# A change to a kernel

A Trainium2 kernel in Tile. Each change is traced through the code before it is run; then its result is given, and at the end why.

## The inputs

From the reference program:

~~~python
D_MODEL = 1024
BATCH = 1
SEQ = 256
DEPTH = 2
GRID_W = 64
CTX_LEN = 256
EPS = 1e-6
N_MOD = 6
MIX_WIDTH = D_MODEL
SGU_DIM = MIX_WIDTH // 4
SGU_HEADS = 4
SGU_HEAD_DIM = SGU_DIM // SGU_HEADS
SGU_CHUNK = 128
S5_DIM = MIX_WIDTH // 4
S5_GROUP = 16
S5_GROUPS = S5_DIM // S5_GROUP
S5_STATE = 64
GLA_DIM = MIX_WIDTH - SGU_DIM - S5_DIM
GLA_HEADS = 8
GLA_DV = GLA_DIM // GLA_HEADS
GLA_DK = GLA_DV // 2
GLA_KEY_DIM = GLA_HEADS * GLA_DK
GLA_RANK = 16
GLA_GATE_TEMP = 16.0
GLA_CHUNK = 64
PEER_HEADS = 8
PEER_NKEYS = 128
PEER_EXPERTS = PEER_NKEYS * PEER_NKEYS
PEER_QDIM = 256
PEER_HALF = PEER_QDIM // 2
PEER_TOPK = 16
PEER_TOKEN_BLOCK = 128
IN_SPLITS = (SGU_DIM, SGU_DIM, S5_DIM, GLA_KEY_DIM, GLA_KEY_DIM, GLA_DIM, GLA_DIM, GLA_RANK, GLA_RANK)
IN_WIDTH = sum(IN_SPLITS)
kernel_name = 'hybrid_sgu_s5_gla_peer_flow_block'
~~~

The reference program's inputs, by name, type and shape:

~~~text
x: float32 [1, 256, 1024]
c: float32 [1, 1024]
ctx: float32 [1, 256, 1024]
c_ctx: float32 [1024]
w_mod: float32 [2, 1024, 6144]
b_mod: float32 [2, 6144]
norm1_g: float32 [2, 1024]
norm2_g: float32 [2, 1024]
w_in: float32 [2, 1024, 2336]
w_out: float32 [2, 1024, 1024]
sgu_w: float32 [2, 4, 128, 128]
sgu_b: float32 [2, 4, 128]
s5_lambda_re: float32 [2, 2, 16, 64]
s5_lambda_im: float32 [2, 2, 16, 64]
s5_b_re: float32 [2, 2, 16, 64, 16]
s5_b_im: float32 [2, 2, 16, 64, 16]
s5_c_re: float32 [2, 2, 16, 16, 64]
s5_c_im: float32 [2, 2, 16, 16, 64]
s5_log_step: float32 [2, 2, 16]
s5_d: float32 [2, 256]
s5_w_glu: float32 [2, 256, 512]
gla_w_gate: float32 [2, 2, 16, 256]
gla_b_gate: float32 [2, 2, 256]
gla_norm_g: float32 [2, 512]
peer_w_query: float32 [2, 1024, 2048]
peer_sub_keys: float32 [2, 2, 8, 128, 128]
peer_expert_u: float32 [2, 16384, 1024]
peer_expert_v: float32 [2, 16384, 1024]
final_norm_g: float32 [1024]
~~~

## The kernel

This version passes the check below. Parts that the changes do not touch are left out, as marked.

~~~python
import math
from contextlib import ExitStack
from itertools import chain
import concourse.bass as bass
import concourse.tile as tile
from concourse import mybir
from concourse._compat import with_exitstack
from concourse.masks import make_identity
F32 = mybir.dt.float32
F32R = mybir.dt.float32r
F16 = mybir.dt.float16
I32 = mybir.dt.int32
U32 = mybir.dt.uint32
AF = mybir.ActivationFunctionType
OP = mybir.AluOpType
# ... lines 16 to 18 left out
EPS = 1e-6
TRP = "bank"
TAG = {"prT": "pr", "prN": "pr", "sgp": "pr", "growp": "pr", "eu1": "pr", "opp": "pr", "zp": "pr", "trp": TRP, "modp": "mod", "modc": "mod"}
BANKS = {"pr": 4, "mod": 1, "bank": 3}
# ... lines 23 to 29 stand in the diff
KEEP = 4
TOGETHER = {0: 4, 1: 3}
SPILL = {0: 22, 1: 0}
AHEAD = 2
ERAW = 5
GPS = 4
# ... lines 36 to 42 stand in the diff
    return bass.AP(tensor=ap.tensor, offset=ap.offset + off, ap=[list(ap.ap[0])] + [list(d) for d in dims])
class Kernel:
    def __init__(self, tc, ins, out, dbg=None):
        self.tc, self.nc, self.i, self.out, self.dbg = tc, tc.nc, ins, out, dbg
    def after(self, *ins):
        es = ExitStack()
        for q in ins:
            es.enter_context(self.tc.issue_after(q.ins))
        return es
    def pool(self, name, side="left", **k):
        return self.tc.tile_pool(name=name, side=side, reuse_waits="tile", **{"bufs": 1, **k})
    def show(self, name, ap):
        if self.dbg is not None:
            self.dbg(self, name, ap)
    def split(self, hi, lo, src, lo_eng=None, hi_eng=None):
        nc = self.nc
# ... lines 59 to 69 stand in the diff
        sh = list(dst.shape)
        nc.gpsimd.tensor_tensor(dst, dst, self.neghalf[:, 0:1].to_broadcast(sh), op=OP.pow)
    def raw(self):
        return self.mix.tile([128, 1024], F32, name="raw", bufs=3)
    def load_w(self, src, lo_eng=None):
        nc, p = self.nc, self.mix
        out = []
        for z in range(2):
            raw = self.raw()
            self.last_w = nc.sync.dma_start(raw, src[:, 1024 * z:1024 * z + 1024])
            hi = p.tile([128, 4, 256], F32R, name="whi", bufs=3)
            lo = p.tile([128, 4, 256], F32R, name="wlo", bufs=3)
            self.split(hi, lo, raw.rearrange("p (c n) -> p c n", c=4), lo_eng=lo_eng or nc.gpsimd)
            out.append((hi, lo))
        return out
    def bank(self, shape, name="bank"):
        t = self.ps.tile([128, 512], F32, name=name, tag=TAG.get(name, "bank"), bufs=BANKS[TAG.get(name, "bank")])
        n = 1
        for s in shape[1:]:
            n *= s
        v = t[:shape[0], :n]
        if len(shape) == 3:
            v = v.rearrange("p (a b) -> p a b", b=shape[2])
        elif len(shape) == 4:
            v = v.rearrange("p (a b c) -> p a b c", b=shape[2], c=shape[3])
        return v
    def setup(self):
# ... lines 97 to 102 stand in the diff
        self.tiny = p.tile([128, 1, 1, 1], F16, name="tiny")
        nc.vector.memset(self.tiny, 2.0 ** -12)
        small = p.tile([128, 3], F32, name="small")
        self.neghalf, self.eps, self.one = (small[:, k:k + 1] for k in range(3))
# ... lines 107 to 112 left out
        for d, op in ((0, OP.is_ge), (1, OP.is_le)):
            m = p.tile([128, 64], I32, name=f"mask{d}")
            nc.vector.tensor_scalar(m, dif, 0, None, op0=op)
            self.mask.append(m)
        self.eye16 = p.tile([128, 16], F32, name="eye16")
        nc.vector.tensor_reduce(self.eye16, self.ident.rearrange("p (a b) -> p b a", b=16), axis=AX.X, op=OP.add)
# ... lines 119 to 124 left out
        idr = self.ident.rearrange("p (a b) -> p b a", b=32)
# ... lines 126 to 146 left out
    def mod_gen(self, l, blocks, load, bank, pool, whole=True):
# ... lines 148 to 174 left out
    def mod_row(self, l, s, ty, pool, bufs=2, bank=None, name="gaterow"):
        nc = self.nc
        row = pool.tile([128, 1024], F32, name=name, bufs=bufs)
# ... lines 178 to 184 left out
    def norm_T(self, l, which, xs, blocks, pool, nat=None, stats=None, apart=()):
# ... lines 186 to 189 left out
        pairs = sorted({b // 2 for b in blocks})
        xs = dict(xs)
        for pr in pairs:
            bs = [b for b in blocks if b // 2 == pr]
            st = pool.tile([128, 2, 2], F32, name="nstat", bufs=2)
# ... lines 195 to 326 left out
    def s5_weights(self, l, p, ins, bank, big, piece, done):
# ... lines 328 to 334 left out
        mag = piece("mag", 0, 0)
# ... lines 336 to 385 left out
        for _ in range(3):
# ... lines 387 to 390 left out
        def turns(cur):
            tt = wide("rt", [128, 2, 2, 8, 32])
            R = [piece("R", d, 0) for d in range(2)]
# ... lines 394 to 418 left out
        for d in range(2):
# ... lines 420 to 426 left out
            bk = [bb[:, z, js, :][:, :, None, :].to_broadcast([128, 8, 8, 16]) for z in range(2)]
            for z in range(2):
# ... lines 429 to 432 left out
                EW = piece("EW", d, z)
# ... lines 434 to 443 left out
        for d in range(2):
# ... lines 445 to 448 left out
            for z in range(2):
                tt = wide("ftt", [128, 8, 9, 16])
                f = piece("FK", d, z)
                cr = bc[:, 2, js, :][:, :, None, :].to_broadcast([128, 8, 9, 16])
                ci = bc[:, 3, js, :][:, :, None, :].to_broadcast([128, 8, 9, 16])
# ... lines 454 to 458 left out
                if z == 0:
                    v.tensor_tensor(fl, fl, tl, op=OP.subtract)
                else:
                    v.scalar_tensor_tensor(fl, fl, -1.0, tl, op0=OP.mult, op1=OP.subtract)
                fk.append(f)
                yield
            kb = bank([128, 2, 128], "kbp")
# ... lines 466 to 470 left out
            for z in range(2):
                done("FK", d, z, fk[z])
# ... lines 473 to 480 left out
            v.scalar_tensor_tensor(kp[:, q, 7, :], self.eye16, dv[:, q:q + 1], kp[:, q, 7, :], op0=OP.mult, op1=OP.add)
        nc.scalar.dma_start(self.kd[l].rearrange("h p x -> p h x"), kp.rearrange("p h t c -> p h (t c)"))
        if l > 0:
# ... lines 484 to 493 stand in the diff
        v = nc.vector
        EW, FK, R, mag = (self.s5w[k] for k in ("EW", "FK", "R", "mag"))
        G4 = lambda nm: self.row([128, 2, 512], nm)
        uT = G4("uT")
        for g, b in enumerate(self.proj_T(w, 0, 512)):
            nc.scalar.copy(uT[:, g].rearrange("p (s m) -> p s m", s=8), b.rearrange("p (m s) -> p s m", s=8))
# ... lines 500 to 505 left out
        v.tensor_copy(d0, mag[:, 0, 0].rearrange("p (d j) -> p d j", d=2)[:, :, :, None].to_broadcast([128, 2, 8, 64]))
# ... lines 507 to 512 left out
        for d in range(2):
            e = []
            for z in range(2):
                b = self.bank([128, 8, 64], f"eu{d}")
                for g in range(16):
                    rhs = u2[:, g, :] if d == 0 else view(u2[:, g, 32:33], [[-32, 2], [1, 32]])
                    hf = slice(64 * (g % 2), 64 * (g % 2) + 64)
                    mm = nc.tensor.matmul(b[hf, g // 2, :], EW[:, d, z, g // 2, hf], rhs, start=True, stop=True)
                e.append(b.rearrange("p j m -> p (j m)"))
            eu.append(e)
        yield mm
        for d in range(2):
            gs, ts = G4("gs"), G4("ts")
            e = eu[d]
            Rr = R[:, d, 0, 0].rearrange("p j m -> p (j m)")
            Ri = R[:, d, 0, 1].rearrange("p j m -> p (j m)")
# ... lines 529 to 532 left out
            for z, zz in ((0, zr), (1, zi)):
                if d == 0:
                    v.tensor_tensor_scan(ts[:, z], dd, zz, 0.0, op0=OP.mult, op1=OP.add)
                else:
                    r = lambda a: view(a[:, 511:512], [[-1, 512]])
                    v.tensor_tensor_scan(r(ts[:, z]), r(dd), r(zz), 0.0, op0=OP.mult, op1=OP.add)
# ... lines 539 to 541 left out
            Rr, Ri = R[:, d, 0, 0, :, src], R[:, d, 0, 1, :, src]
            for z in range(2):
                nc.gpsimd.memset(hin[:, z, d, :, zc:zc + 1], 0.0)
                v.tensor_tensor(t[0], g[z], Rr, op=OP.mult)
                v.tensor_tensor(t[1], g[1 - z], Ri, op=OP.mult)
# ... lines 547 to 559 stand in the diff
                for odd in range(2):
                    g = 8 * q + 2 * gg + odd
                    hf = slice(64 * odd, 64 * odd + 64)
                    for n, (d, z) in enumerate(((0, 0), (0, 1), (1, 0), (1, 1))):
                        if d == 0:
                            rhs = FK[hf, 0, z, g // 2, 1:9, :].rearrange("p k c -> p (k c)")
                        else:
                            rhs = view(FK[hf, 1, z, g // 2, 8, 0:1], [[-16, 8], [1, 16]])
                        nc.tensor.matmul(bb[odd][:, gg, :], hin[hf, z, d, g // 2, :], rhs, start=n == 0, stop=False)
                for odd in range(2):
                    g = 8 * q + 2 * gg + odd
                    mm = nc.tensor.matmul(bb[odd][:, gg, :], u2[:, g, :], D[:, g, :], start=False, stop=True)
            for odd in range(2):
                src = bb[odd].rearrange("p g (t c) -> p t g c", c=16)
                dst = view(gy[:, 0, 128 * q + 16 * odd:128 * q + 16 * odd + 1], [[256, 8], [32, 4], [1, 16]])
                for h in range(2):
                    nc.scalar.activation(dst[:, 4 * h:4 * h + 4], src[:, 4 * h:4 * h + 4], AF.Gelu_apprx_tanh)
            yield mm
        self.show("gy", gy)
        n = 512 - c_out
        gyT = G4("gyT")
        for q in range(2):
            b = self.bank([128, 8, 64], "gyp")
            for t in range(8):
                nc.tensor.transpose(b[:, t, :], gy[:, t, q * 128:(q + 1) * 128], self.ident[:64, :64])
            nc.scalar.copy(gyT[:, q, :].rearrange("p (n t) -> p t n", t=8), b)
        wg = G4("wglu")
        nc.sync.dma_start(wg, self.i["s5_w_glu"][l])
        for q in range(2):
            zz = []
            for m in (q, q + 2):
                b = self.bank([128, n], f"zp{m // 2}")
# ... lines 592 to 600 stand in the diff
        nb = 4 - c_out // 128
        vg = p.tile([128, nb, 256], F32, name="sguv", tag="sguv", bufs=1)
        with self.after(*self.last_exp):
            for k, b in enumerate(bs_v):
                nc.scalar.activation(vg[:, k, :], b, AF.Gelu_apprx_tanh)
        yield
        sq = p.tile([128, nb, 256], F32, name="sgusq", bufs=1)
        nc.gpsimd.tensor_tensor(sq, vg, vg, op=OP.mult)
        st = p.tile([128, 2, nb * 4], F32, name="sgust", bufs=1)
        nc.vector.tensor_reduce(st[:, 0], sq.rearrange("p b (h d) -> p (b h) d", d=64), axis=AX.X, op=OP.add)
        self.rstd(st[:, 1], st[:, 0], 64)
        nc.vector.tensor_tensor(vg.rearrange("p b (h d) -> p (b h) d", d=64), vg.rearrange("p b (h d) -> p (b h) d", d=64),
                                st[:, 1][:, :, None].to_broadcast([128, nb * 4, 64]), op=OP.mult)
# ... lines 614 to 621 left out
        for pr in range(2):
            b = self.bank([128, nb, 128], "sgp")
            for k in range(nb):
# ... lines 625 to 628 left out
            t = p.tile([128, nb, 128], F32, name="sgut", tag="sgusq", bufs=1)
            nc.vector.tensor_tensor(t, b, bs[:, pr, :][:, None, :].to_broadcast([128, nb, 128]), op=OP.add)
            c = self.cat[:, pr, c_out:]
# ... lines 632 to 639 left out
    def evac_pos(self, dst, b, c0, scale=1.0):
# ... lines 641 to 646 left out
    def projections(self, l, c_out, sp):
        nc, i = self.nc, self.i
        n = 512 - c_out
        blocks = range(c_out // 128, 4)
        W = lambda k: self.load_w(i["w_in"][l, k])
# ... lines 652 to 686 left out
        sg = self.sgu(l, self.proj_N(W(1), blocks), c_out, sp)
        next(sg)
        yield "sv"
        yield from sg
# ... lines 691 to 700 left out
    def gate_logs(self):
        nc, v = self.nc, self.nc.vector
        self.la, e2 = [], []
        for d in range(2):
            la, e = self.row([128, 2, 512], "la"), self.row([128, 2, 512], "e")
            for g in range(2):
                b = self.bank([128, 512], "zap")
                self.za = nc.tensor.matmul(b, self.wup[:, d, g * 128:(g + 1) * 128], self.zT, start=True, stop=True)
                v.tensor_scalar(la[:, g], b, self.bup[:, d, g:g + 1], None, op0=OP.add)
            v.scalar_tensor_tensor(e, la, -1.0, la, op0=OP.mult, op1=OP.max)
            self.la.append(la), e2.append(e)
        tab = nc.scalar.preload_act_table_set("natural_log_exp_and_others")
        self.tc.keep_in_program_order(tab)
        with self.tc.issue_after(tab.ins):
            for d in range(2):
                nc.scalar.activation(e2[d], e2[d], AF.Exp, scale=-1.0)
            for d in range(2):
                nc.scalar.activation(e2[d], e2[d], AF.Ln, bias=self.one[:, 0:1])
# ... lines 719 to 743 stand in the diff
                else:
                    r = lambda a: view(a[:, 511:512], [[-1, 512]])
                    v.tensor_tensor_scan(r(bcum[:, g]), r(reset[1]), r(la[:, g]), 0.0, op0=OP.mult, op1=OP.add)
# ... lines 747 to 770 stand in the diff
                bg = bcum[:, g].rearrange("p (c s) -> p c s", s=64)[:, first_o:, :]
                v.tensor_tensor(tg, bg, bg[:, :, ref:ref + 1].to_broadcast([128, nch, 64]), op=OP.subtract)
            nc.scalar.activation(qr[:, :, o], t[:, :, o], AF.Exp, scale=S)
            v.tensor_tensor(qr[:, :, o], qr[:, :, o], qT[:, :, o], op=OP.mult)
            self.last_exp.append(nc.scalar.activation(t[:, :, o], t[:, :, o], AF.Exp, scale=-S))
            v.tensor_tensor(t[:, :, o], t[:, :, o], kT[:, :, o], op=OP.mult)
            KR.append(t), QR.append(qr)
            qe = bcum
# ... lines 779 to 786 stand in the diff
            kvb = [self.bank([128, 2, 4, 64], f"kvp{c2}") for c2 in range(2)]
            kn, dec = KN[d], DEC[d]
            for g in range(2):
                for c in range(8):
                    rs = slice(64 * (c % 2), 64 * (c % 2) + 64)
                    for hh in range(4):
                        h = 4 * g + hh
# ... lines 794 to 800 stand in the diff
                for a, c in zip(order[1:-1], order[2:]):
                    v.scalar_tensor_tensor(sin[:, g, c, :], sin[:, g, a, :], dec[:, 8 * g + a:8 * g + a + 1],
                                           kvb[a % 2][:, g, a // 2, :], op0=OP.mult, op1=OP.add)
            SIN.append((sin, order[0]))
            yield mm
            kr, qr = KR[d], QR[d]
            for hh in range(4):
                b = self.bank([128, 8, 64], f"scp{hh % 2}").rearrange("p (g k) t -> p g k t", g=2)
                hs = slice(32 * hh, 32 * hh + 32)
                for g in range(2):
                    for blk in range(b0, 4):
                        for c2 in range(2):
                            ps = slice(blk * 128 + c2 * 64, blk * 128 + c2 * 64 + 64)
                            mm = nc.tensor.matmul(b[64 * c2:64 * c2 + 64, g, blk, :], kr[hs, g, ps], qr[hs, g, ps],
                                             start=True, stop=True, tile_position=(32 * hh, 64 * c2))
                mk = self.mask[d][:, None, :].to_broadcast([128, 4 - b0, 64])
                if d == 0:
                    for g in range(2):
                        v.copy_predicated(at[:, hh, g, b0:], mk, b[:, g, b0:])
                else:
                    t1 = self.row([128, 2, 4, 64], "at1")
# ... lines 822 to 824 left out
                    nc.gpsimd.tensor_tensor(at[:, hh, :, b0:], at[:, hh, :, b0:], t1[:, :, b0:], op=OP.add)
            yield mm
        self.show("at", at)
        with self.after(*self.last_exp):
# ... lines 829 to 835 stand in the diff
            two = [diag[(2 * n + d) % 4] for d in range(2)]
            for d, (sin, c0) in enumerate(SIN):
                ks = [k for k in range(2) if pair[k] != c0]
                src = sin[:, :, pair[0]:pair[1] + 1:2, :][:, :, ks[0]:ks[-1] + 1, :]
                for hh in range(4):
                    hs = slice(32 * hh, 32 * hh + 32)
                    (nc.scalar.copy, v.tensor_copy)[hh % 2](two[d][hs, :, ks[0]:ks[-1] + 1, 64 * hh:64 * hh + 64], src[hs])
            ob = self.bank([128, 512], "opp")
            for k, c in enumerate(pair):
                rs = slice(64 * (c % 2), 64 * (c % 2) + 64)
                for g in range(2):
                    ops = [(slice(256 * g, 256 * g + 256), QE[d][:, g, 64 * c:64 * c + 64], two[d][:, g, k, :], (0, 64 * k))
                           for d in range(2) if c != SIN[d][1]]
                    for hh in range(4):
                        hs = slice(64 * (4 * g + hh), 64 * (4 * g + hh) + 64)
                        ops.append((hs, at[rs, hh, g, c // 2, :], vn[rs, c // 2, hs], (64 * (c % 2), 64 * k)))
                    for z, (cs, a, r, tp) in enumerate(ops):
                        mm = nc.tensor.matmul(ob[64 * k:64 * k + 64, cs], a, r, start=z == 0, stop=z == len(ops) - 1,
                                              tile_position=tp)
            for _ in range(FILL[0] * (2 if first_o else 1)):
                next(self.fill, None)
# ... lines 857 to 863 stand in the diff
            if n % 2 == 0:
                tb = [self.bank([128, 2, 256], "otp") for _ in range(2)]
            for m in range(4):
                t_ = tb[m // 2][:, m % 2].rearrange("p (q s t) -> p q s t", s=2, t=64)[:, :, pair[0] % 2]
                nc.tensor.transpose(t_, on[:, 0, 2 * m:2 * m + 2, :].rearrange("p h d -> p (h d)"), self.ident)
            if n % 2 == 1:
                for m in range(4):
                    c_, t_, gain = self.cat[:, 4 + m], tb[m // 2][:, m % 2], self.gng[:, m:m + 1]
# ... lines 872 to 877 left out
            yield mm
    def row(self, shape, name):
        return self.rowp.tile(shape, F32, name=name, tag="row", bufs=4)
    def behind(self, mm, gen, n, force=False):
        with self.after(*([mm] if force and mm is not None else [])):
            for _ in range(n):
                next(gen, None)
    def mixer(self, l):
        nc, i = self.nc, self.i
        full = l < DEPTH - 1
        c_out = 0 if full else 256
        n = 512 - c_out
        blocks = range(c_out // 128, 4)
        with ExitStack() as es:
            self.mix = es.enter_context(self.pool(f"mix{l}"))
            self.ps = es.enter_context(self.pool(f"psm{l}", bufs=8, space=PSUM))
            with self.pool(f"s5_{l}", side="right") as self.s5:
                place = self.s5_store()
                kp = es.enter_context(self.pool(f"kz{l}"))
# ... lines 897 to 899 left out
                with self.pool(f"nrm{l}") as norm_pool:
                    self.fill = self.mod_gen(l, range(4, 10), self.mod_load, self.bank, self.mix)
                    if l == 0:
                        with self.pool(f"s5t{l}", side="right") as s5t:
                            mg = self.mod_gen(l, (0, 2, 1, 3), self.mod_load, self.bank, self.mix)
                            self.extra = norm_pool
                            ins = self.s5_loads(l, s5t)
                            for _ in range(4):
                                next(mg)
                            for b in range(4):
                                self.xk[b] = self.row([128, 1024], f"x{b}")
                                nc.sync.dma_start(self.xk[b], self.xd[b])
                            sw = self.s5_weights(l, s5t, ins, self.bank, 4, place, lambda *a: None)
                            while next(sw) != "turns":
                                pass
                            for _ in mg:
# ... lines 916 to 918 left out
                            with self.after(*self.last_norm):
                                for _ in sw:
# ... lines 921 to 924 left out
                cp = es.enter_context(self.pool(f"cat{l}"))
                self.qT = cp.tile([128, 2, 512], F32, name="qT")
                self.cat = cp.tile([128, 8, 512], F32, name="cat")
# ... lines 928 to 930 left out
                sp = es.enter_context(self.pool(f"sgu{l}"))
                with self.pool(f"s5r{l}", side="right") as self.s5r:
                    with self.after(*([self.last_mod] if l == 0 else [])):
                        w2 = self.load_w(i["w_in"][l, 2])
                    if l > 0:
# ... lines 936 to 949 stand in the diff
                self.h2n = self.selp.tile([128, 1024], F32, name="h2n")
            with self.pool(f"res{l}", side="right") as rp:
                xs = {}
                w0 = self.load_w(i["w_out"][l, 0])
                for b in blocks:
                    xs[b] = self.row([128, 1024], f"xr{b}")
                    nc.sync.dma_start(xs[b], self.xd[b])
                gr = {ty: self.mod_row(l, 2, ty, rp) for ty in sorted({b // 2 for b in blocks})}
                cT = (self.hp.tile([128, 8, 512], F32R, name="hTh", bufs=1),
                      self.hp.tile([128, 8, 512], F32R, name="hTl", bufs=1))
                for c in range(0, 8, 2):
                    s = (slice(None), slice(c, c + 2), slice(c_out, 512))
                    self.split(cT[0][s], cT[1][s], self.cat[s])
                self.hT = cT
                ss = rp.tile([128, 4, 4], F32, name="ss")
                for k in range(4):
                    for _ in range(FILL[1]):
                        next(self.fill, None)
                    cs = slice(256 * k, 256 * k + 256)
                    for b, pb in zip(blocks, self.proj_N(w0 if k == 0 else self.load_w(i["w_out"][l, k]), blocks)):
# ... lines 970 to 973 left out
                for b in blocks:
                    nc.scalar.dma_start(self.xscr[b], xs[b])
                self.xd = {**self.xd, **{b: self.xscr[b] for b in blocks}}
                self.show("x1", xs[2])
                self.norm_T(l, 1, xs, blocks, rp, nat=self.gathered[l], stats=ss, apart=blocks)
            self.tvp = self.es_tv.enter_context(self.pool(f"tv{l}", side="right"))
            with self.pool(f"qk{l}", side="right") as qp:
                self.query(l, qp, c_out)
    def topk_head(self, b, h, s, p):
        v = self.nc.vector
        tv, ti, tp, po = self.tk[b]
# ... lines 985 to 993 left out
        for o, a0, na, n in ((0, 0, 4, 16), (64, 4, 12, 4)):
            v.tensor_tensor(cf[:, o:o + na * n].rearrange("p (a b) -> p a b", b=n),
                            tv[:, 2 * h, a0:a0 + na][:, :, None].to_broadcast([128, na, n]),
                            tv[:, 2 * h + 1, 0:n][:, None, :].to_broadcast([128, na, n]), op=OP.add)
        a, bb = tp[:, h, 0:8], tp[:, h, 8:16]
        v.max(a, cf)
        v.max_index(po[:, h, 0:8], a, cf)
# ... lines 1001 to 1015 stand in the diff
                        op=OP.mult)
        tf = p.tile([128, 16, 16], F32, name="tif", bufs=nb)
        v.tensor_copy(tf, ti)
        pos = po.rearrange("p h k -> p (h k)")
        ab = p.tile([128, 2, 128], U32, name="psel", bufs=nb)
        t = p.tile([128, 2, 128], U32, name="qsel", bufs=nb)
        late, a1 = t[:, 0], t[:, 1]
        v.tensor_scalar(late, pos, 6, None, op0=OP.logical_shift_right)
        v.tensor_scalar(ab[:, 0], pos, 4, None, op0=OP.logical_shift_right)
        v.tensor_scalar(a1, pos, 2, None, op0=OP.logical_shift_right)
        v.tensor_scalar(a1, a1, 12, None, op0=OP.subtract)
        v.copy_predicated(ab[:, 0], late, a1)
        v.tensor_scalar(late, late, -12, 15, op0=OP.mult, op1=OP.add)
        v.tensor_tensor(ab[:, 1], pos, late, op=OP.bitwise_and)
        for g in range(2):
            r = p.tile([128, 8, 16, 8], F32, name="keyr", bufs=nb)
            part = lambda o: view(tf[:, g, o:o + 1], [[32, 8], [0, 16], [1, 8]])
            nc.scalar.copy(r, part(0))
            for bit in (3, 2, 1, 0):
                n = 1 << bit
                m = p.tile([128, 8, 16], U32, name="bsel", bufs=4)
                v.tensor_scalar(m.rearrange("p h k -> p (h k)"), ab[:, g], n, None, op0=OP.bitwise_and)
                dst = r[:, :, :, 0:n] if n > 1 else w[:, g].rearrange("p (h k) -> p h k", k=16)[:, :, :, None]
                if n == 1:
                    v.tensor_copy(dst, r[:, :, :, 0:1])
                v.copy_predicated(dst, m[:, :, :, None].to_broadcast([128, 8, 16, n]), part(8) if n == 8 else r[:, :, :, n:2 * n])
        return w
    def query(self, l, p, c_out):
        nc, i = self.nc, self.i
        n = 512 - c_out
        blocks = list(range(c_out // 128, 4))
        keys = p.tile([128, 16, 128], F32, name="keys")
        nc.sync.dma_start(keys, i["keysT"][l])
        self.tk = {}
        for b in blocks:
            pool = self.selp if b == self.gathered[l] else self.tvp
            self.tk[b] = (pool.tile([128, 16, 16], F32, name=f"tv{b}"), pool.tile([128, 16, 16], U32, name=f"ti{b}"),
                          pool.tile([128, 8, 16], F32, name=f"tp{b}"), pool.tile([128, 8, 16], U32, name=f"po{b}"))
        for h in range(8):
            qT = p.tile([128, 2, n], F32, name="qTq", bufs=2)
            for g, b in enumerate(self.proj_T(self.load_w(i["w_query"][l, h]), c_out, n)):
                nc.scalar.copy(qT[:, g], b)
            for b in blocks:
                sb = self.bank([128, 2, 128], "sp")
                cs = slice(b * 128 - c_out, b * 128 - c_out + 128)
# ... lines 1061 to 1063 left out
                nc.scalar.copy(s, sb)
                if b == self.gathered[l]:
                    nc.scalar.dma_start(self.s0[h], s.rearrange("p g k -> p (g k)"))
                    continue
                self.topk_head(b, h, s, p)
    def gates(self, l, blocks, p, ps):
        nc = self.nc
# ... lines 1071 to 1078 stand in the diff
                sels[b] = self.selp.tile([128, 4, 128, 2], F16, name=f"sel{b}", bufs=1)
                g = sp.tile([128, 2, 128], F32, name="gsel", bufs=2)
                nc.scalar.copy(sels[b][:, 0:2], tb[:, 0:2, :, None].to_broadcast([128, 2, 128, 2]))
                nc.scalar.mul(g[:, 0], tb[:, 2], 2.0 ** 14)
                nc.vector.tensor_copy(sels[b][:, 2], g[:, 0, :, None].to_broadcast([128, 128, 2]))
                nc.vector.tensor_tensor(g[:, 1], g[:, 0], sels[b][:, 2, :, 0], op=OP.subtract)
                nc.vector.tensor_scalar(sels[b][:, 3], g[:, 1, :, None].to_broadcast([128, 128, 2]), 2.0 ** 12, None,
                                        op0=OP.mult)
        self.es_tv.close()
        self.gt0 = self.selp.tile([128, 4 * len(blocks), 4, 32], F32, name="gt0")
        with self.pool(f"gate{l}", side="right") as p:
            for k, b in enumerate(blocks):
                sel = sels[b]
                for tg in range(4):
                    st = p.tile([128, NI1, 32], F32, name="gst", bufs=2)
                    for q in range(32 // OHT):
                        t = 32 * tg + OHT * q
                        ts = (128, OHT, 64, 2)
                        io = self.iota.rearrange("p (a b) -> p a b", b=2)[:, None].to_broadcast(ts)
                        at = lambda z: sel[:, z, t:t + OHT][:, :, None].to_broadcast(ts)
                        one = lambda nm: p.tile([128, OHT, 64, 2], F16, name=nm, bufs=OHB)
                        o2, o2s, oh, ol = one("oh2"), one("oh2s"), one("oh1h"), one("oh1l")
                        nc.vector.tensor_tensor(o2, io, at(1), op=OP.is_equal)
# ... lines 1102 to 1106 left out
                        else:
                            nc.gpsimd.tensor_tensor(o2s, o2, self.tiny.to_broadcast(ts), op=OP.mult)
                        nc.vector.tensor_tensor(ol, io, at(0), op=OP.is_equal)
                        nc.vector.tensor_tensor(oh, ol, at(2), op=OP.mult)
                        nc.vector.tensor_tensor(ol, ol, at(3), op=OP.mult)
                        flat = lambda a, z: a[:, z].rearrange("p a b -> p (a b)")
                        for z0 in range(0, OHT, 4):
# ... lines 1114 to 1118 left out
                            nc.scalar.mul(st[:, :, o:o + 4], pb.rearrange("p t i -> p i t"), 2.0 ** -14)
                    nc.gpsimd.tensor_copy(self.gt0[:, 4 * k + tg], st[:, 0:4, :])
                    nc.scalar.dma_start(gd[4 * k + tg], st.rearrange("p i t -> p (i t)"))
        return gd
    def gather_gen(self, l, b, es):
        nc, i = self.nc, self.i
        v = nc.vector
        with self.pool(f"selg{l}", side="right") as sp:
            for h in range(8):
                s = sp.tile([128, 2, 128], F32, name="s", bufs=2)
# ... lines 1129 to 1135 stand in the diff
            t = sp.tile([128, 128], F32, name="gix")
            v.tensor_scalar(t, w[:, 0], 128.0, float(l * 16384), op0=OP.mult, op1=OP.add)
            v.tensor_tensor(idx, t, w[:, 1], op=OP.add)
        yield 10
        p = es.enter_context(self.pool(f"gat{l}", side="right"))
# ... lines 1141 to 1143 left out
        def gather(src, j):
            r = self.row([128, 1024], "grow")
# ... lines 1146 to 1169 left out
    def peer(self, l, dense):
        nc, i = self.nc, self.i
        nb = len(dense)
# ... lines 1173 to 1176 left out
        with ExitStack() as es:
            p = es.enter_context(self.pool(f"peer{l}"))
            acts_a = es.enter_context(self.pool(f"acta{l}"))
            es_b = es.enter_context(ExitStack())
# ... lines 1181 to 1183 left out
            pu_ = es.enter_context(self.pool(f"psu{l}", space=PSUM))
            with self.pool(f"psg{l}", space=PSUM) as gp:
                gd = self.gates(l, dense, p, gp)
            pa = es.enter_context(self.pool(f"psa{l}", space=PSUM))
            p2 = es.enter_context(self.pool(f"peerv{l}", side="right"))
            acc = [[pa.tile([128, 512], F32, name=f"acc{b}{h}", bufs=1) for h in range(2)] for b in range(nb)]
            acts, gt, rows, todo, left = {}, {}, {}, [], []
            def stream(src, nm, lo_eng):
                raw = p.tile([128, 1024], F32, name="eraw", bufs=ERAW)
                nc.sync.dma_start(raw, src)
                hi = p.tile([128, 1024], F32R, name=nm + "hi", bufs=2)
                lo = p.tile([128, 1024], F32R, name=nm + "lo", bufs=2)
                self.split(hi, lo, raw, lo_eng=lo_eng)
                return hi, lo
            def U(e):
                hi, lo = stream(i["ut"][l, e], "u", nc.gpsimd)
                self.u_lo = self.last_lo
                pu = pu_.tile([128, nt], F32, name="pu", bufs=2)
                hs = lambda t, c: t[:, c, c0:c0 + nt]
                self.mm3(pu, [((hi[:, c * 128:(c + 1) * 128], lo[:, c * 128:(c + 1) * 128]), (hs(hh, c), hs(hl, c)))
                              for c in range(8)])
                if e < 4 * per:
                    if e % per == 0:
                        rows[0] = self.row([128, per, nt], "actr")
                    acts[e] = rows[0][:, e % per]
                elif e < 4 * per + spill:
                    acts[e] = p.tile([128, nt], F32, name="aout", bufs=2)
                elif e < lead - KEEP:
# ... lines 1212 to 1218 stand in the diff
            def back(e):
                if e in away:
                    acts[e] = p.tile([128, nt], F32, name="ain", bufs=AHEAD + 1)
                    nc.sync.dma_start(acts[e], away[e])
            def V(e):
                if e == 0:
                    gt[0] = self.gt0
                elif e % 4 == 0:
                    gt[0] = p2.tile([128, 4 * nb, 4, 32], F32, name="gt", bufs=2)
# ... lines 1228 to 1231 left out
                a = acts.pop(e)
# ... lines 1233 to 1235 left out
                nc.scalar.copy(w[:, 0], a)
                self.v_lo = nc.vector.tensor_tensor(w[:, 1], a, w[:, 0].bitcast(F32), op=OP.subtract)
                todo.append((e, hi, lo, w))
                if 0 < late < TOGETHER[l]:
                    return
                for b in range(nb):
                    bs = slice(128 * b, 128 * b + 128)
                    for e_, hi, lo, w in todo:
                        for z, (wk, r) in enumerate(((0, hi), (0, lo), (1, hi))):
# ... lines 1245 to 1257 left out
                t = pu_.tile([128, 512], F32, name="pu", bufs=2)
# ... lines 1259 to 1267 left out
            def side():
# ... lines 1269 to 1305 left out
            for k, b in enumerate(sorted(out)):
# ... lines 1307 to 1309 left out
                st = ep.tile([128, 2], F32, name="fst", bufs=2) if last else self.xst[:, b]
# ... lines 1311 to 1334 left out
                return p.tile([128, 16], F32, name="mag", bufs=1)
            return p.tile([128, *shapes[nm]], F32, name=nm + "st", tag="wide", bufs=4)
# ... lines 1337 to 1345 left out
        for (nm, d, z), t in self.s5d.items():
# ... lines 1347 to 1384 left out
    def tiles(w, ncol=256):
# ... lines 1386 to 1418 left out
def kernel(**inputs):
# ... lines 1420 to 1423 left out
    ins = {k[3:-5]: nc.dram_tensor(k, v.shape, mybir.dt.from_np(v.dtype), kind="ExternalInput").ap()
# ... lines 1425 to 1430 left out
~~~

## The check

Each version is built for the chip and then run in the instruction-level simulator with its race detector on. The run must end, and the outputs must be finite and agree with the reference within bounds. A version can fail by a data race, a semaphore race, a deadlock, NaN or inf, wrong values, a read of memory that it has not written, or a refusal by the build. The simulator fills memory that was never written with NaN and refuses most reads of bytes that still belong to an earlier tile. Tile gives a tile its slot at its first write; tiles of one tag take their slots in the order in which the code first writes them, while other ready work may be reordered; a deadlock over slots is found when the kernel is built.

## Change 1, to the kernel above

~~~diff
--- before.py
+++ after.py
@@ -23,7 +23,7 @@
 MRAW = 2
 EXTRA = 4
 FILL = (2, 1)
-PLAN = {"s5": ((3, 1, 0, 0, 0),) * 2, "gla": ((3, 1, 0, 0, 1, 1, 1),) * 2}
+PLAN = {"s5": ((4, 0, 1, 0, 0, 0), (4, 0, 0, 0, 0, 0)), "gla": ((1, 1, 1, 1, 1, 1), (1, 2, 3, 1))}
 DEPTH = 2
 NI1 = 128
 LEAD = {0: 40, 1: 42}
@@ -36,7 +36,6 @@
 OHT = 8
 OHB = 3
 OSC = "avp"
-T4 = 7
 RATE = 2.4
 NEG = -3.0e38
 def view(ap, dims, off=0):
@@ -59,11 +58,9 @@
         (hi_eng or nc.scalar.copy)(hi, src)
         self.last_lo = (lo_eng or nc.vector).tensor_tensor(lo, src, hi.bitcast(F32), op=OP.subtract)
     def mm3(self, out, pairs):
-        n, tot = 0, 3 * len(pairs)
-        for (lh, ll), (rh, rl) in pairs:
-            for a, b in ((lh, rh), (lh, rl), (ll, rh)):
-                self.nc.tensor.matmul(out, a, b, start=n == 0, stop=n == tot - 1)
-                n += 1
+        ops = [q for (lh, ll), (rh, rl) in pairs for q in ((lh, rh), (lh, rl))] + [(ll, rh) for (_, ll), (rh, _) in pairs]
+        for n, (a, b) in enumerate(ops):
+            self.nc.tensor.matmul(out, a, b, start=n == 0, stop=n == len(ops) - 1)
     def rstd(self, dst, ss, cnt):
         nc = self.nc
         nc.vector.tensor_scalar(dst, ss, 1.0 / cnt, EPS, op0=OP.mult, op1=OP.add)
@@ -97,6 +94,9 @@
         nc, p = self.nc, self.cp
         self.ident = p.tile([128, 128], F32, name="ident")
         make_identity(nc, self.ident)
+        self.reset = p.tile([128, 520], F16, name="reset")
+        nc.gpsimd.memset(self.reset, 1.0)
+        nc.gpsimd.memset(self.reset[:, 0:513:64], 0.0)
         self.iota = p.tile([128, 128], F16, name="iota")
         nc.gpsimd.iota(self.iota, pattern=[[1, 128]], base=0, channel_multiplier=0,
                        allow_small_or_imprecise_dtypes=True)
@@ -484,10 +484,10 @@
             yield from turns(cur)
     def s5_store(self):
         p = self.s5
-        self.s5w = {"EW": p.tile([128, 2, 2, 8, 128], F32, name="EW", tag="X16"),
+        self.s5w = {"mag": p.tile([128, 1, 1, 16], F32, name="mag"),
                     "FK": p.tile([128, 2, 2, 8, 9, 16], F32, name="FK"),
-                    "R": p.tile([128, 2, 1, 2, 8, 64], F32, name="R"),
-                    "mag": p.tile([128, 1, 1, 16], F32, name="mag")}
+                    "EW": p.tile([128, 2, 2, 8, 128], F32, name="EW"),
+                    "R": p.tile([128, 2, 1, 2, 8, 64], F32, name="R")}
         return lambda nm, d, z: self.s5w[nm][:, d, z]
     def s5_run(self, l, w, c_out):
         nc, p = self.nc, self.s5r
@@ -547,13 +547,14 @@
                 for a, b_, o in ((0, 63, 1),) if d == 0 else ((0, 32, 32), (32, 63, 0)):
                     v.tensor_tensor(hin[:, z, d, :, o:o + b_ - a], t[0][:, :, a:b_], t[1][:, :, a:b_],
                                     op=OP.subtract if z else OP.add)
+        yield mm
         D = self.cat[:, 4:8].rearrange("p a t -> p (a t)").rearrange("p (g c) -> p g c", c=128)
         kdf = self.kd[l].rearrange("h p x -> (h p) x")
         for s in range(8):
             src = bass.AP(tensor=kdf.tensor, offset=kdf.offset + (7 - s) * 16, ap=[[240, 16], [3840, 16], [1, 128]])
             (nc.sync, nc.scalar)[s % 2].dma_start(D[16 * s:16 * s + 16], src)
         self.show("hin", hin)
-        gy = self.s5.tile([64, 8, 256], F32, name="gy", tag="X16")
+        gy = self.cat[0:64, 0:4].rearrange("p a t -> p (a t)").rearrange("p (t c) -> p t c", c=256)
         for q in range(2):
             bb = [self.bank([64, 4, 128], f"yp{z}") for z in range(2)]
             for gg in range(4):
@@ -592,9 +593,9 @@
                 for k in range(2):
                     mm = nc.tensor.matmul(b, wg[:, k, m * 128:(m + 1) * 128], gyT[:, k, c_out:], start=k == 0, stop=k == 1)
                 zz.append(b)
-            sg = self.row([128, n], "s5sg")
+            sg = self.cat[:, 2 + q, c_out:]
             nc.scalar.activation(sg, zz[1], AF.Sigmoid)
-            nc.vector.tensor_tensor(self.cat[:, 2 + q, c_out:], sg, zz[0], op=OP.mult)
+            nc.vector.tensor_tensor(sg, sg, zz[0], op=OP.mult)
         yield mm
     def sgu(self, l, bs_v, c_out, p):
         nc = self.nc
@@ -719,25 +720,25 @@
         for d in range(2):
             v.scalar_tensor_tensor(self.la[d], self.la[d], 0.0, e2[d], op0=OP.min, op1=OP.subtract)
     def gla(self, l, c_out):
-        nc, p = self.nc, self.gp
+        nc = self.nc
         v = nc.vector
         qT, kT, zT, vn = self.qT, self.kT, self.zT, self.vn
         first_o = c_out // 64
         o = slice(c_out, 512)
         S = 1.0 / 16.0
-        rs_ = p.tile([128, 520], F32, name="reset")
-        nc.gpsimd.memset(rs_, 1.0)
-        nc.gpsimd.memset(rs_[:, 0:513:64], 0.0)
-        reset = (rs_[:, 0:512], rs_[:, 1:513])
-        row = lambda nm: self.row([128, 2, 512], nm)
-        keep = lambda nm: p.tile([128, 2, 512], F32, name=nm, tag="T4", bufs=T4)
+        reset = (self.reset[:, 0:512], self.reset[:, 1:513])
+        sp = self.s5
+        ab = sp.tile([128, 4, 2, 512], F32, name="bk", tag="EW")
+        bcums, kts = (ab[:, 0], ab[:, 1]), (ab[:, 2], ab[:, 3])
+        kq = sp.tile([128, 2, 2, 512], F32, name="kq", tag="R")
+        krs = (kq[:, 0], self.row([128, 2, 512], "kr"))
+        qrs = (kq[:, 1], self.row([128, 2, 512], "qr"))
+        decs = [sp.tile([128, 16], F32, name=f"dec{d}") for d in range(2)]
+        osts = [sp.tile([128, 2, 8], F32, name=f"ost{k}") for k in range(4 - first_o // 2)]
         QE, QR, KR, KN, DEC, SIN = [], [], [], [], [], []
         self.last_exp = []
-        mm = self.za
-        yield mm
         for d in range(2):
-            la = self.la[d]
-            bcum = keep("bcum")
+            la, bcum = self.la[d], bcums[d]
             for g in range(2):
                 if d == 0:
                     v.tensor_tensor_scan(bcum[:, g], reset[0], la[:, g], 0.0, op0=OP.mult, op1=OP.add)
@@ -747,24 +748,13 @@
             bv = bcum.rearrange("p g (c s) -> p (g c) s", s=64)
             last, ref = (63, 32) if d == 0 else (0, 31)
             bl = bv[:, :, last:last + 1]
-            dec = p.tile([128, 16], F32, name="dec", bufs=2)
-            nc.scalar.activation(dec[:, :, None], bl, AF.Exp, scale=S)
-            DEC.append(dec)
-            kt = row("kt")
+            nc.scalar.activation(decs[d][:, :, None], bl, AF.Exp, scale=S)
+            DEC.append(decs[d])
+            kt = kts[d]
             v.tensor_tensor(kt.rearrange("p g (c s) -> p (g c) s", s=64), bl.to_broadcast([128, 16, 64]), bv, op=OP.subtract)
             nc.scalar.activation(kt, kt, AF.Exp, scale=S)
             nc.gpsimd.tensor_tensor(kt, kt, kT, op=OP.mult)
-            kn = p.tile([128, 4, 256], F32, name="ktn", bufs=2)
-            KN.append(kn)
-            for hb in range(2):
-                b = self.bank([128, 2, 256], "ktp")
-                for k in range(2):
-                    for g in range(2):
-                        mm = nc.tensor.transpose(b[:, k, g * 128:(g + 1) * 128],
-                                            kt[:, g, (2 * hb + k) * 128:(2 * hb + k + 1) * 128], self.ident)
-                nc.scalar.copy(kn[:, 2 * hb:2 * hb + 2, :], b)
-            yield mm
-            t, qr = keep("kr"), keep("qr")
+            t, qr = krs[d], qrs[d]
             nch = 8 - first_o
             for g in range(2):
                 tg = t[:, g].rearrange("p (c s) -> p c s", s=64)[:, first_o:, :]
@@ -779,8 +769,21 @@
             self.last_exp.append(nc.scalar.activation(qe[:, :, o], bcum[:, :, o], AF.Exp, scale=S))
             nc.gpsimd.tensor_tensor(qe[:, :, o], qe[:, :, o], qT[:, :, o], op=OP.mult)
             QE.append(qe)
+        yield self.za
+        p = self.gp
+        big = sp.tile([128, 8 + 4 + 4, 256], F32, name="ak", tag="FK")
+        at = big[:, 0:8].rearrange("p (a b c) d -> p a b (c d)", a=4, b=2).rearrange("p a b (c d) -> p a b c d", d=64)
+        for d in range(2):
+            kt, kn = kts[d], big[:, 8 + 4 * d:12 + 4 * d]
+            KN.append(kn)
+            for hb in range(2):
+                b = self.bank([128, 2, 256], "ktp")
+                for k in range(2):
+                    for g in range(2):
+                        mm = nc.tensor.transpose(b[:, k, g * 128:(g + 1) * 128],
+                                            kt[:, g, (2 * hb + k) * 128:(2 * hb + k + 1) * 128], self.ident)
+                nc.scalar.copy(kn[:, 2 * hb:2 * hb + 2, :], b)
             yield mm
-        at = p.tile([128, 4, 2, 4, 64], F32, name="at", bufs=1)
         nc.gpsimd.memset(at, 0.0)
         b0 = first_o // 2
         for d in range(2):
@@ -794,7 +797,7 @@
                         mm = nc.tensor.matmul(kvb[c % 2][32 * hh:32 * hh + 32, g, c // 2, :], kn[rs, c // 2, h * 32:h * 32 + 32],
                                          vn[rs, c // 2, h * 64:h * 64 + 64], start=True, stop=True,
                                          tile_position=(64 * (c % 2), 32 * hh))
-            sin = p.tile([128, 2, 8, 64], F32, name="sin", bufs=2)
+            sin = kts[d].rearrange("p g (c s) -> p g c s", s=64)
             order = list(range(8)) if d == 0 else [3, 2, 1, 0, 7, 6, 5, 4]
             for g in range(2):
                 v.tensor_copy(sin[:, g, order[1], :], kvb[order[0] % 2][:, g, order[0] // 2, :])
@@ -829,7 +832,8 @@
             for q in range(2):
                 sl = (slice(None), slice(4 + 2 * q, 6 + 2 * q), o)
                 nc.scalar.activation(self.cat[sl], self.cat[sl], AF.Silu)
-        diag = [p.tile([128, 2, 2, 256], F32, name="sin2", tag="T4", bufs=T4) for _ in range(4)]
+        two = sp.tile([128, 2, 2, 2, 256], F32, name="sin2", tag="R")
+        diag = [two[:, 0], two[:, 1]] + [p.tile([128, 2, 2, 256], F32, name="sin2", bufs=2) for _ in range(2)]
         for t in diag:
             nc.gpsimd.memset(t, 0.0)
         for n, pair in enumerate(((0, 2), (1, 3), (4, 6), (5, 7))[first_o // 2:]):
@@ -857,7 +861,7 @@
             on = self.row([128, 2, 8, 64], "on")
             nc.scalar.activation(on[:, 1], ob.rearrange("p (h d) -> p h d", d=64), AF.Square)
             nc.scalar.copy(on[:, 0], ob.rearrange("p (h d) -> p h d", d=64))
-            st = p.tile([128, 2, 8], F32, name="ost", bufs=2)
+            st = osts[n]
             v.tensor_reduce(st[:, 0], on[:, 1], axis=AX.X, op=OP.add)
             self.rstd(st[:, 1], st[:, 0], 64)
             v.tensor_tensor(on[:, 0], on[:, 0], st[:, 1][:, :, None].to_broadcast([128, 8, 64]), op=OP.mult)
@@ -936,14 +940,17 @@
                         self.s5_fetch(("mag",))
                     run = self.s5_run(l, w2, c_out)
                     proj = self.projections(l, c_out, sp)
+                    gla = self.gla(l, c_out)
                     for k, mm in enumerate(run):
+                        if k == 2:
+                            next(gla)
                         self.behind(mm, proj, PLAN["s5"][l][k])
                         if l > 0 and k == 0:
                             with self.after(self.last_w):
                                 self.s5_fetch(("EW", "FK", "R"))
-            with self.pool(f"gla{l}", side="right") as self.gp:
-                for k, mm in enumerate(self.gla(l, c_out)):
-                    self.behind(mm, proj, PLAN["gla"][l][k] if k < len(PLAN["gla"][l]) else 0)
+                with self.pool(f"gla{l}", side="right") as self.gp:
+                    for k, mm in enumerate(gla):
+                        self.behind(mm, proj, PLAN["gla"][l][k] if k < len(PLAN["gla"][l]) else 0)
             self.show("cat", self.cat)
             self.selp = self.es_sel.enter_context(self.pool(f"sel{l}", side="right"))
             if self.gathered[l] is not None:
@@ -1001,15 +1008,17 @@
         v.match_replace(cf, a, cf, NEG)
         v.max(bb, cf)
         v.max_index(po[:, h, 8:16], bb, cf)
-    def pick(self, b, p, nb=2):
+    def pick_exp(self, b, p, nb):
+        tp = self.tk[b][2]
+        e = p.tile([128, 8, 16], F32, name="esel", bufs=nb)
+        self.nc.vector.tensor_tensor(e, tp, tp[:, :, 0:1].to_broadcast([128, 8, 16]), op=OP.subtract)
+        return e, self.nc.scalar.activation(e, e, AF.Exp)
+    def pick(self, b, p, e, nb=2):
         nc = self.nc
         v = nc.vector
         tv, ti, tp, po = self.tk[b]
         w = p.tile([128, 3, 128], F32, name="wsel", bufs=nb)
-        e = p.tile([128, 8, 16], F32, name="esel", bufs=nb)
         st = p.tile([128, 8], F32, name="ssel", bufs=nb)
-        v.tensor_tensor(e, tp, tp[:, :, 0:1].to_broadcast([128, 8, 16]), op=OP.subtract)
-        nc.scalar.activation(e, e, AF.Exp)
         v.tensor_reduce(st, e, axis=AX.X, op=OP.add)
         v.reciprocal(st, st)
         v.tensor_tensor(w[:, 2].rearrange("p (h k) -> p h k", k=16), e, st[:, :, None].to_broadcast([128, 8, 16]),
@@ -1071,8 +1080,10 @@
         gd = self.dp.tile([4 * len(blocks), 128, NI1 * 32], F32, name=f"gd{l}", bufs=1)
         sels = {}
         with self.pool(f"selx{l}", side="right") as sp:
+            es = {b: self.pick_exp(b, sp, len(blocks)) for b in blocks}
+            self.sel_exp = [x for _, x in es.values()]
             for b in blocks:
-                w = self.pick(b, sp)
+                w = self.pick(b, sp, es[b][0])
                 tb = ps.tile([128, 3, 128], F32, name="selp", tag="gps", bufs=GPS)
                 for z in range(3):
                     nc.tensor.transpose(tb[:, z], w[:, z], self.ident)
@@ -1129,7 +1140,7 @@
                 nc.sync.dma_start(s.rearrange("p g k -> p (g k)"), self.s0[h])
                 self.topk_head(b, h, s, sp)
                 yield 4
-            w = self.pick(b, sp, 1)
+            w = self.pick(b, sp, self.pick_exp(b, sp, 1)[0], 1)
             gate = self.selp.tile([128, 128], F32, name="ggate")
             idx = self.selp.tile([128, 128], I32, name="gidx")
             v.tensor_copy(gate, w[:, 2])
@@ -1212,7 +1223,8 @@
                     acts[e] = acts_b.tile([128, nt], F32, name="act", bufs=lead - KEEP - 4 * per - spill)
                 else:
                     acts[e] = acts_a.tile([128, nt], F32, name="act", bufs=KEEP + 1)
-                nc.scalar.activation(acts[e], pu, AF.Gelu_apprx_tanh)
+                with self.after(*(self.sel_exp if e == 0 else [])):
+                    nc.scalar.activation(acts[e], pu, AF.Gelu_apprx_tanh)
                 if 0 <= e - 4 * per < spill:
                     away[e] = self.dp.tile([128, nt], F32, name=f"act{l}_{e}")
                     nc.scalar.dma_start(away[e], acts.pop(e))
~~~

### Trace

1. Hunks in order.
- `PLAN` gets new counts: "s5" six entries, "gla" six (l=0) or four (l=1). `T4` goes.
- `mm3` issues all `ll*rh` products last.
- `setup` adds `self.reset`, F16 [128, 520].
- `s5_store` gives EW its own tag; `gy` moves to `self.cat[0:64, 0:4]`; a `yield mm` follows the hin loop.
- `sg` becomes `self.cat[:, 2 + q, c_out:]`.
- `gla` is split: scans and exponentials before `yield self.za`, transposes after it. Its buffers reuse tags EW, R, FK of `self.s5`, plus two "row" slots.
- `mixer` calls `next(gla)` at k == 2 and opens the gla pool inside the s5 pool.
- `pick_exp` is split from `pick`; `U(0)` issues after `sel_exp`.

2. `mm3`: with 8 pairs `ops` has 16 + 8 = 24 entries; n=0 carries start and n=23 carries stop. Every product appears once. The list is iterated twice, but `len(pairs)` was already required, so it is not a generator. One group, one bank: only fp32 rounding order moves.

3. `reset`: zeros land at 0, 64, ..., 512. Forward uses elements 0:512, zero at each chunk start. Backward uses 1:513, so index 63 reads element 64, which is zero, and index 511 reads element 512. 0 and 1 are exact in F16, and the Trainium skill says VectorE converts inputs to fp32 internally. Both memsets precede every scan.

4. Which yield is k == 2? Printed yields in `s5_run`: after the eu matmuls, after hin, one per q (two), final: five. At l=1 EW is fetched in the k == 0 turn, while the eu matmuls read it, so a hidden yield must stand before them. Then k=0 is before eu, k=1 after eu, k=2 after hin, k=3 and 4 are the q turns, k=5 is final: six, matching six entries and the old five plus one. So `next(gla)` runs once EW and R have had their last reads: EW in eu, R in hin.

5. Sizes per partition. EW 2·2·8·128·4 = 16384; `bk` 4·2·512·4 = 16384. R 2·2·8·64·4 = 8192; `kq` 8192; `sin2` in tag R 2·2·2·256·4 = 8192. FK 18432; `ak` 16·256·4 = 16384. Does `name="R"` imply tag R? The passing code's `name="sgusq"` followed by `tag="sgusq"` relies on that default. Each fits its slot.

6. Slot order. EW → bk: bk's first write is the bcum scan, after the eu reads. R → kq → sin2: kq is written after hin and last read by the d=0 scores; sin2 is first written by the diag memset, after the scores. FK → ak: FK is read in the q loop and ak first written by the `kn` copy after `yield self.za`, hence after `run` ends. No older tile has a reader later than its successor's first write, so no slot cycle follows.

7. Inside bk: bcum0, bcum1, kt0, kt1. `sin = kts[d]...` is written after both transposes, which precede the state loop. Those are accesses of one tile, so the tracker orders them. `sin` leaves chunk order[0] stale, but `ks` omits c0 and `if c != SIN[d][1]` omits the matmul. `bcums[d]` stays live as QE and nothing reuses it.

8. Views. `big[:, 0:8]` with a=4, b=2 gives c=1, then [128, 4, 2, 4, 64], as the old `at`. kn takes 8:12 and 12:16, disjoint from `at`'s memset. `two` is rebound in the pair loop only after `diag` has captured `two[:, 0]` and `two[:, 1]`, each [128, 2, 2, 256]. `osts` has 4 entries at l=0 and 2 at l=1, equal to the pair counts.

9. Row slots, four. la0 and la1 are live through gs and ts, as before, leaving two. After the scans both are dead; kr and qr of d=1 then hold two until the d=1 scores. gyT and wglu need two together, and sg no longer takes one: 2 + 2 = 4. In the d=1 scores at1 has the other two. It fits exactly, and gyT and wglu are released by matmuls that need no row. No deadlock here.

10. gy in cat: 4·512 = 2048 = 8·256 elements, contiguous, so `view`'s steps 256, 32, 1 hold. Both q turns of transposes read gy before the Sigmoid writes cat[2+q], in program order. D occupies cat[4:8], disjoint. In place `sg` × zz[0] reads one PSUM operand, which is legal.
   Does `sgu` write cat[:, 0:2] before gy? It comes after "sv". In the old plan its `after(*self.last_exp)` would have been useful only at the ninth step (4+3+1+0+0, then 1). At l=0 four steps precede `next(gla)` and the fifth follows it, still before gy. The fifth step's text is left out; nothing printed puts a cat write there.

11. Projection steps. The old gla started after 3+1 = 4 steps; now `next(gla)` also has 4, so `self.la`, `self.za`, `self.vn` exist. kT and qT are now read after 4 steps rather than 7 and 8; who writes them in which step is left out. vn is first read after 7 steps on either layer (5+1+1, and 4+1+2), against 9 before. Totals are 11 on both layers against 12; whether the twelfth did work is left out. These points stay open without a printed line against them.

12. Pools: s5r closes before the gla pool opens on the right above s5, so the stack order holds, and `p = self.gp` is read only after `yield self.za`, when the pool is open. `decs` and `osts` are new tags of s5 made under an open s5r; `gates` does the same with `self.selp` under `selx`. The gla phase shrinks: about 43.5 KB plus 8 KB against about 55 KB. The s5 and peer phases grow by roughly 1.6 KB at most (1040 of it reset); the total cannot be formed.

13. `last_exp`: gla resets the list and fills it with all exps at k == 2, before "sv" reads it. `pick_exp`: esel has bufs `len(blocks)`, so all e tiles coexist, each used once by its `pick`. `sel_exp` holds activations emitted before U(0) on the same engine, so the edge points backward and forms no cycle. `tp` is read before `es_tv.close()`.

14. Weighing: no printed fault. The riskiest access is kT and qT at `next(gla)`, resting on unprinted projection steps, with gy in cat next; for gy the closing line is the transpose loop ahead of the Sigmoid. Buffer sizes and the four-row count match exactly. The forecast is a pass, with kT/qT order and space as remaining doubts.

Verdict before the run: it passes the check (chance of passing: 69 in 100).

### Result

The version passed the check.

## Why change 1 passed

A near version deadlocked:

~~~text
DeadlockException: Deadlock detected!
Tile sin2_2268 (needed by I-2271, InstMemset from kernel.py::840) is waiting for a slot of tag 'R' of pool 's5_0' (bufs=1); all of that tag's slots are held by kq_1263.
Tile s5sg_1553 (needed by I-1554, InstActivation from kernel.py::599) is waiting for a slot of tag 'row' of pool 'row' (bufs=4); all of that tag's slots are held by gyT_1524, kr_1264, qr_1265, wglu_1545.
Tile zp1_1559 (needed by I-1560, InstMatmult from kernel.py::596) is waiting for a slot of tag 'bank' of pool 'psm0' (bufs=3); all of that tag's slots are held by zp0_1547, zp0_1556, zp1_1550.
[cut]
~~~

From that version to this one (the hunks that bear on the fault; 7 others are left out):

~~~diff
--- before.py
+++ after.py
@@ -596,7 +594,7 @@
                     mm = nc.tensor.matmul(b, wg[:, k, m * 128:(m + 1) * 128], gyT[:, k, c_out:], start=k == 0, stop=k == 1)
                 zz.append(b)
-            sg = self.row([128, n], "s5sg")
+            sg = self.cat[:, 2 + q, c_out:]
             nc.scalar.activation(sg, zz[1], AF.Sigmoid)
-            nc.vector.tensor_tensor(self.cat[:, 2 + q, c_out:], sg, zz[0], op=OP.mult)
+            nc.vector.tensor_tensor(sg, sg, zz[0], op=OP.mult)
         yield mm
     def sgu(self, l, bs_v, c_out, p):
~~~

The tightest place is the four slots of tag "row". `krs` and `qrs` now take one row each for d=1, first written in the early `next(gla)` and held until the d=1 scores. `gyT` and `wglu` take the other two until the last gated-unit matmul. This version puts the sigmoid in `self.cat[:, 2 + q, c_out:]`, so no fifth row is asked for.

The near version had `sg = self.row([128, n], "s5sg")`. Its message shows the result: s5sg_1553 waits while gyT_1524, kr_1264, qr_1265 and wglu_1545 hold every row. Without the sigmoid, zp0_1547, zp1_1550 and zp0_1556 are not drained; those names are not in `TAG`, so they fill all three slots of "bank", and zp1_1559 waits. `gyT` and `wglu` cannot end without those matmuls, while the scores that would free kr, qr and kq take banks coming later in the code; hence sin2_2268 waits on kq_1263.

The old kernel also had the s5sg row, but its kr and qr lay in tag "T4" of the gla pool. The rule, slots per tag taken in order of first write, comes from the section "The check"; the message shows the holders of each slot.

On a chip. No chip run of this version is shown, and a pass in the simulator leaves that open.

The trace in hindsight. Step 9 decided it: "sg no longer takes one: 2 + 2 = 4". It counted the rows that the near version overfilled.

Step 11 is false in "against 12": the old plan has 4 s5 steps and 3+1+0+0+1+1+1 = 7 gla steps, so 11, the same total as now on both layers. The doubt about a twelfth step therefore had no object. Two wordings are also too wide. Step 13 has `last_exp` filled "with all exps", but only two of the five Exp activations per direction are appended. Step 14 has the buffer sizes "match exactly", but by step 5's own figures `ak` takes 16384 of FK's 18432 bytes. Neither changes the forecast.

The pass settles for the simulator the kT, qT and vn order and the space, which steps 11 and 12 left open. Step 4's hidden yield and step 10's fifth projection step rested on left-out lines, as did step 12's growth bound, since the number of `esel` buffers depends on an unprinted block count.

To carry over. When a change moves long-lived tiles into a shared tag and first writes them earlier, count that tag's holders at each later request, and check whether the work that would free them needs slots of another tag held by the waiter.
